# A change to a kernel

A Trainium2 kernel in raw Bass. Each change is traced through the code before it is run; then its result is given, and at the end why.

## The inputs

From the reference program:

~~~python
D_MODEL = 1024
BATCH = 1
SEQ = 2048
DEPTH = 2
CHUNK = 64
D_MIX = D_MODEL
HEAD_DIM = 64
ATT_WIDTH = D_MIX // 2
ATT_HEADS = ATT_WIDTH // HEAD_DIM
ATT_KV_HEADS = ATT_HEADS // 4
ATT_GROUP = ATT_HEADS // ATT_KV_HEADS
KV_WIDTH = ATT_KV_HEADS * HEAD_DIM
WINDOW = 128
WINDOW_CHUNKS = WINDOW // CHUNK
POOL_WIDTH = D_MIX // 4
POOL_WINDOWS = (2, 4, 8, 16)
POOL_GROUPS = len(POOL_WINDOWS)
POOL_GROUP_DIM = POOL_WIDTH // POOL_GROUPS
RET_WIDTH = D_MIX // 4
RET_HEADS = RET_WIDTH // HEAD_DIM
ROPE_BASE = 10000.0
IN_SIZES = (ATT_WIDTH, KV_WIDTH, KV_WIDTH, POOL_WIDTH, RET_WIDTH, RET_WIDTH, RET_WIDTH, RET_WIDTH)
D_IN = sum(IN_SIZES)
IN_SPLITS = [int(s) for s in np.cumsum(IN_SIZES)[:-1]]
N_EXPERTS = 32
N_EXPERT_GROUPS = 8
EXPERTS_PER_GROUP = N_EXPERTS // N_EXPERT_GROUPS
TOP_K = 2
D_EXPERT = D_MODEL // 2
EPS = 1e-6
kernel_name = "hybrid_swa_pool_retention_grouped_moe"
_drawn_inputs = setup_inputs
def setup_inputs(seed: int = 0) -> dict:
    key = jax.random.key(seed)
    ks = jax.random.split(key, 16)
    f32 = jnp.float32
    n = lambda k, shape, sc: jax.random.normal(k, shape, f32) * sc
    return {
        "x": n(ks[0], (BATCH, SEQ, D_MODEL), 1.0),
        "norm_mix": 1.0 + n(ks[1], (DEPTH, D_MODEL), 0.1),
        "w_in": n(ks[2], (DEPTH, D_MODEL, D_IN), D_MODEL ** -0.5),
        "q_norm": 1.0 + n(ks[3], (DEPTH, HEAD_DIM), 0.1),
        "k_norm": 1.0 + n(ks[4], (DEPTH, HEAD_DIM), 0.1),
        "sinks": n(ks[5], (DEPTH, ATT_HEADS), 0.5),
        "pool_w": n(ks[6], (DEPTH, POOL_GROUPS, POOL_GROUP_DIM, POOL_GROUP_DIM), POOL_GROUP_DIM ** -0.5),
        "pool_scale": 1.0 + n(ks[7], (DEPTH, POOL_WIDTH), 0.1),
        "w_out": n(ks[8], (DEPTH, D_MIX, D_MODEL), 0.5 * D_MIX ** -0.5),
        "norm_ffn": 1.0 + n(ks[9], (DEPTH, D_MODEL), 0.1),
        "router_w": n(ks[10], (D_MODEL, N_EXPERTS), D_MODEL ** -0.5),
        "router_b": n(ks[11], (N_EXPERTS,), 0.01),
        "w_gate": n(ks[12], (DEPTH, N_EXPERTS, D_MODEL, D_EXPERT), D_MODEL ** -0.5),
        "w_up": n(ks[13], (DEPTH, N_EXPERTS, D_MODEL, D_EXPERT), D_MODEL ** -0.5),
        "w_down": n(ks[14], (DEPTH, N_EXPERTS, D_EXPERT, D_MODEL), 0.5 * D_EXPERT ** -0.5),
    }
def setup_inputs(seed=0):
    import zlib
    import numpy as np
    out = dict(_drawn_inputs(seed))
    spreads = {}
    factors = {'sinks': 6.636}
    for name, (base, spread) in spreads.items():
        noise = np.random.default_rng([zlib.crc32(name.encode()), seed]).standard_normal(out[name].shape)
        drawn = base * np.exp(spread * noise) if base else spread * noise
        out[name] = __import__('jax').numpy.asarray(drawn.astype(out[name].dtype))
    for name, factor in factors.items():
        out[name] = (out[name] * factor).astype(out[name].dtype)
    return out
~~~

## The kernel

This version passes the check below. Parts that the changes do not touch are left out, as marked.

~~~python
from contextlib import ExitStack
import numpy as np
import concourse.bass as bass
from concourse import mybir
P = 128
SEQ, D, DEPTH = 2048, 1024, 2
TILES = SEQ // P
DC = D // P
DIN = 2048
HD = 64
QW, KVW, UW, RW = 512, 128, 256, 256
Q0, K0, V0 = 0, QW, QW + KVW
U0 = V0 + KVW
RQ0 = U0 + UW
RV0, RG0 = RQ0 + 2 * RW, RQ0 + 3 * RW
NE, DE = 32, 512
# ... lines 17 to 38 left out
FACTORED = range(2, 14)
PRODS = 4 * WHOLE + 7 * len(FACTORED) + 4
ACT_OUTS = 4 * WHOLE + 4 * len(FACTORED) + 4
DVE_OUTS = 3 * len(FACTORED)
SLOTS = 4
FACTORED_BLOCKS = 7 * len(FACTORED)
# ... lines 45 to 108 left out
def small_parameters(norm_mix, norm_ffn, q_norm, k_norm, sinks, pool_w, pool_scale, router_w, router_b):
    both = lambda a: np.concatenate([a, a], 1)[:, :, None]
# ... lines 111 to 117 left out
    router = np.broadcast_to(by_quarters(router_w, 0).reshape(1, P, DC * NE), (DEPTH, P, DC * NE))
    bias = np.broadcast_to(router_b.reshape(1, 1, NE), (DEPTH, P, NE))
    return np.ascontiguousarray(np.concatenate(
        [np.repeat(norm_mix.reshape(DEPTH, 4, PIECE), 32, 1), per_chunk(norm_ffn), both(q_norm), both(k_norm), heads, maps,
         per_chunk(pool_scale), router, bias, by_quarters(norm_ffn, 1).reshape(DEPTH, P, DC)], 2))
def program(nc, x, small, w_in, w_out, w_gate, w_up, w_down, consts_d, rot_d, pads_d, out):
# ... lines 124 to 128 left out
    with ExitStack() as ctx:
# ... lines 130 to 133 left out
        bank = [ctx.enter_context(nc.psum_tensor(f"bank{i}", [P, 512], F32)) for i in range(8)]
        bA, bB, bC, bD, bE, bF, bIP0, bIP1 = bank
# ... lines 136 to 140 left out
        ident, before, ones, causal = (const(n) for n in ("ident", "before", "ones", "causal"))
# ... lines 142 to 187 left out
        ring = [wts[:, 2048 * k:2048 * k + 2048].rearrange("p (d c) -> p d c", d=4) for k in range(SLOTS)]
# ... lines 189 to 209 left out
        raw_uT, uT, sums, sums2 = (part("mix", 2 * (P + n)).rearrange("p (j n) -> p j n", j=2) for n in (0, 16, 16, 16))
# ... lines 211 to 235 left out
        ring_full = [sem(f"ring_full{k}") for k in range(SLOTS)]
        made_ready, made_stored = sem("made_ready"), [sem(f"made_stored{k}") for k in range(3)]
        prod_done, act_out, dve_out = sem("prod_done"), sem("act_out"), sem("dve_out")
# ... lines 239 to 255 left out
        neg_max, exp_done, probs_ready = sem("neg_max"), sem("exp_done"), sem("probs_ready")
        inner_ready, pe_h2T, h2T_ready, pe_router = sem("inner_ready"), sem("pe_h2T"), sem("h2T_ready"), sem("pe_router")
        pe_ykv, kvd_read, ysq_ready, z_ready = sem("pe_ykv"), sem("kvd_read"), sem("ysq_ready"), sem("z_ready")
        exp_gate, silu_ready, yc_ready = sem("exp_gate"), sem("silu_ready"), sem("yc_ready")
        pe_pT, pT_ready, maps_ready, pe_fold, fold_ready = sem("pe_pT"), sem("pT_ready"), sem("maps_ready"), sem("pe_fold"), sem("fold_ready")
        pe_uT, uT_ready, pool_ready = sem("pe_uT"), sem("uT_ready"), sem("pool_ready")
# ... lines 262 to 265 left out
        parts_read, exp_router, picks_ready, pe_rank = sem("parts_read"), sem("exp_router"), sem("picks_ready"), sem("pe_rank")
# ... lines 267 to 277 left out
        def gu_at(f, k, w):
            n = 2 * f + k
            return (bC, bD, bE)[n // 3][:, (n % 3) * w:(n % 3) * w + w]
# ... lines 281 to 294 left out
        def wait_alone(e, s, value):
            e.wait_ge(s, value)
            e.sem_inc(passed, 1)
# ... lines 298 to 304 left out
        def prod_of(l, s, j):
            return l * PRODS + 4 * WHOLE + (s - 2) * 7 + j + 1
# ... lines 307 to 318 left out
        def rows_of(t):
            return proj[0 if t == TILES - 1 else t % 4]
        def columns(t, n):
            return rows_of(t)[:, 512 * n:512 * n + 512]
# ... lines 323 to 328 left out
        def slot_full(l, k):
            return l * (BLOCKS // SLOTS * 16) + (k // SLOTS + 1) * 16
# ... lines 331 to 343 left out
        def _(e):
# ... lines 345 to 347 left out
            with e.Fori(0, DEPTH) as l:
# ... lines 349 to 398 left out
                def load_block(k):
                    j = k % 7
                    if k >= FACTORED_BLOCKS:
                        n, d = (k - FACTORED_BLOCKS) // 2, 4 * ((k - FACTORED_BLOCKS) % 2)
                    else:
                        n, d = 2 * (k // 7 % 2) + (j == 5), 4 * (j in (1, 5))
                    if k < FACTORED_BLOCKS and j in (2, 3, 4, 6):
                        i = k // 7 % 2 * 4 + {4: 0, 3: 1, 2: 2, 6: 3}[j]
                        src = wt[i * P:i * P + P, :]
                    else:
                        src = w_in[bass.ds(l, 1), n, :, d * 512:(d + 4) * 512].rearrange("o p c -> p (o c)")
                    e.dma_start(ring[k % SLOTS].rearrange("p d c -> p (d c)"), src).then_inc(ring_full[k % SLOTS], 16)
# ... lines 411 to 413 left out
                    e.dma_start(out[rows(s - 1), :], xr[1 - b]).then_inc(x_stored, 16)
                    if s < TILES - 1:
                        if s > 1:
                            wait_alone(e, h2T_ready, t0 - 1)
                        wait_alone(e, x_stored, t0 * 16)
                        for a in range(4):
                            e.dma_start(hq[32 * a:32 * a + 32, :].rearrange("p (g c) -> p g c", g=4),
                                        out[rows(s - 1), PIECE * a:PIECE * a + PIECE].rearrange("(g s) c -> s g c", g=4)).then_inc(hq_full, 16)
                def step(s, b, front, back, tail):
                    t0 = l * TILES + s
                    if s == TILES:
                        wait_alone(e, slots_written, (t0 - 2) * 32)
                        wait_alone(e, chosen_ready, l + 1)
                        chosen0 = e.value_load(chosen[0:1, 0:1], min_val=0, max_val=NE - 1)
                        e.dma_start(tab[:, 0, 0, :], table[bass.ds(e.snap(chosen0 * STRIDE), P), :]).then_inc(early_in, 16)
# ... lines 429 to 434 stand in the diff
                            wait_alone(e, rows0_in, h0 + 16)
                        e.dma_start(hrows[rows(s - 2), :], h2n if s <= TILES else hq).then_inc(h_stored, 16)
                    if front:
                        if tail:
                            wait_alone(e, rope_ready, t0 - 1)
                        e.dma_start(rt[b].rearrange("p n h d -> p (n h d)"), rot_d[rows(s), :]).then_inc(rt_full[b], 16)
                        if s == 0:
                            wait_alone(e, hT_ready, t0 + 1)
                            load_pieces(1)
                            load_x(xr[b], xr_full[b], s)
                            load_rest()
                            wait_alone(e, hT_ready, t0 + 2)
                            load_pieces(2)
                            for i in range(4):
                                store_made(i)
                            wait_alone(e, hT_ready, t0 + 3)
                            load_pieces(3)
                            for i in range(4, 8):
                                store_made(i)
                            clear()
                        if tail:
                            wait_alone(e, x_stored, (t0 - 1) * 16)
                            load_x(xr[b], xr_full[b], s)
                    if s == 1:
                        for k, n in enumerate((2, 3, 3)):
                            wait_alone(e, made_stored[k], (l + 1) * n * 16)
                        wait_alone(e, prod_done, whole_prod(l, 2, 1))
                        for k in range(SLOTS):
                            load_block(k)
# ... lines 464 to 470 stand in the diff
                        for n in range(2):
                            wait_alone(e, prod_done, whole_prod(l, TILES - 1, n))
                            for k in range(2):
                                load_block(FACTORED_BLOCKS + SLOTS + 2 * n + k)
                    if s + 4 < TILES:
                        wait_alone(e, hT_ready, t0 + 4)
                        load_pieces(s + 4)
                    if back and s != TILES - 1:
                        store_x(s, b)
                def load_weights(i, b, n=None):
                    for g in range(2):
                        for k, w in enumerate((w_gate, w_up)):
                            src = w[bass.ds(l, 1), bass.ds(i, 1), :, :].rearrange("o u (p d) f -> p (o u d) f", d=DC)
                            e.dma_start(wexp[:, b, g, k * 2048:(k + 1) * 2048].rearrange("p (d f) -> p d f", d=4),
                                        src[:, 4 * g:4 * g + 4, :]).then_inc(w_full[g][b], 16)
# ... lines 486 to 539 left out
        def _(e):
# ... lines 541 to 561 left out
            with e.Fori(0, DEPTH) as l:
                def step(s, b, front, back, tail):
                    t0 = l * TILES + s
                    o = 1 - b
                    if back:
# ... lines 567 to 570 left out
                    if front:
                        wait_columns(lambda on, n: wait_alone(e, on, n), l, s, 2)
                        wait_alone(e, rt_full[b], half_count(l, s, b))
                        src = rows_of(s)[:, RQ0:RQ0 + 512].rearrange("p (h k d) -> p h k d", h=8, k=2)
                        dst = rk.rearrange("p (h k d) -> p h k d", h=8, k=2)
                        cos, sin = rt[b][:, 0], rt[b][:, 1]
                        if back:
# ... lines 578 to 586 left out
                        if back:
                            wait_alone(e, pe_pv, t0)
                        wait_columns(lambda on, n: wait_alone(e, on, n), l, s, 1)
                        e.tensor_copy(v0w[b][0:64, :], rows_of(s)[0:64, V0:V0 + KVW])
                        e.drain()
                        e.tensor_copy(v0w[o][64:128, :], rows_of(s)[64:128, V0:V0 + KVW]).then_inc(vw_ready, 1)
# ... lines 593 to 598 left out
                        wait_alone(e, uT_ready, t0 + 1)
                        e.tensor_copy(uT[:, :, 16:], raw_uT)
# ... lines 601 to 626 left out
                    if tail:
# ... lines 628 to 699 left out
        def _(e):
# ... lines 701 to 706 left out
            with e.Fori(0, DEPTH) as l:
                a(warm[:, :], cst[:, 0:1], ACT.Copy)
# ... lines 709 to 717 left out
                def whole_columns(t, n):
                    e.wait_ge(prod_done, whole_prod(l, t, n))
                    a(columns(t, n), bIP[n % 2][:, :], ACT.Copy).then_inc(act_out, 1)
                def partial_columns(s, i):
                    n = 2 * (s % 2)
                    t, u = pair_of(s)
                    e.wait_ge(prod_done, prod_of(l, s, (0, 2, 4, 5)[i]))
                    a((columns(t, n), columns(u, n), columns(u, n + 1), columns(t, n + 1))[i], bIP0[:, :], ACT.Copy).then_inc(act_out, 1)
                def folded(j):
                    e.wait_ge(pe_fold, l * 2 + j + 1)
                    for k in range(2):
                        a(wout[:, 4 + j, 512 * k:512 * k + 512], (bC, bD, bE, bF)[2 * j + k][:, :], ACT.Copy)
                    e.drain().then_inc(fold_ready, 1)
                def step(s, b, front, back, tail):
# ... lines 732 to 750 left out
                    if back:
                        e.wait_ge(pe_qkrT, t0)
                        for g in range(2):
                            a(qT[:, g].rearrange("p c j n -> p j c n"),
                              bC[:, 256 * g:256 * g + 256].rearrange("p (j c n) -> p j c n", j=2, c=2), ACT.Copy, scale=qgs[:, 0:1])
                        a(kTr[:, :, :, o], bD[:, 0:256].rearrange("p (g c n) -> p g c n", g=2, c=2), ACT.Copy,
                          scale=kg).then_inc(qkT_ready, 1)
                        wait_columns(e.wait_ge, l, s - 1, 3)
                        a(eg, rows_of(s - 1)[:, RG0:RG0 + RW], ACT.Exp, scale=-1.0).then_inc(exp_gate, 1)
                    if s in FACTORED:
# ... lines 761 to 764 left out
                    if back:
                        e.wait_ge(neg_max, t0)
                        for k in range(2):
                            for g in range(4):
                                n = 4 * k + g
                                a(pr[:, k, g], (bC, bD)[k][:, g * P:(g + 1) * P], ACT.Exp, bias=stat[:, 16 + n:17 + n],
                                  scale=1.0, accum_out=stat[:, 24 + n:25 + n])
                        a(stat[:, 40:48], stat[:, 32:40], ACT.Exp).then_inc(exp_done, 1)
# ... lines 773 to 775 left out
                        whole_columns(TILES - 1, 2 * (s - TILES + 2))
                    def router_in():
                        e.wait_ge(pe_parts, t0 - 1)
                        a(logits4, bA[:, 0:P], ACT.Copy).then_inc(parts_read, 1)
                    def router():
                        e.wait_ge(r2_ready, t0 - 1)
                        e.wait_ge(pe_router, t0 - 1)
                        a(es, bA[:, 256:288], ACT.Exp, scale=stat[:, 1:2]).then_inc(exp_router, 1)
                    def sumsq_new(s, o):
                        e.wait_ge(x_new, (l * TILES + s) * 2)
                        a(squares, xr[o], ACT.Square, accum_out=stat[:, 4:5]).then_inc(sumsq_2, 1)
                    def h2T_in():
                        e.wait_ge(pe_h2T, l * 2 + s - TILES + 1)
                        a(h2T[:, 4:8], bB[:, :].rearrange("p (d n) -> p d n", d=4), ACT.Copy).then_inc(h2T_half, 1)
                        if s > TILES:
                            a(h2T[:, 0:4], bA[:, :].rearrange("p (d n) -> p d n", d=4), ACT.Copy)
# ... lines 792 to 804 stand in the diff
                        a(hq, own, ACT.Copy, scale=stat[:, 5:6]).then_inc(h2n_ready, 1)
                    if back:
                        e.wait_ge(pe_ykv, t0)
                        for k in range(2):
                            a(ysq[:, k], (bE, bF)[k][:, 256:384].rearrange("p (h e) -> p h e", h=2), ACT.Square)
                        e.drain().then_inc(ysq_ready, 1)
                    if front:
                        if s > 0:
# ... lines 813 to 820 stand in the diff
                        partial_columns(s, 3)
                    if back:
                        e.wait_ge(pe_pT, t0)
                        for k in range(2):
                            a(prT[:, k].rearrange("p g n -> p (g n)"), (bC, bD)[k][:, :], ACT.Copy)
                        e.drain().then_inc(pT_ready, 1)
                        if s + 3 < TILES:
                            sumsq_front(s + 3)
                        if s == TILES:
                            sumsq_new(TILES - 1, b)
                            h2T_in()
                    if s in (TILES - 2, TILES - 1):
                        whole_columns(TILES - 1, 2 * (s - TILES + 2) + 1)
                    if back:
                        e.wait_ge(pe_pv, t0)
                        a(mixT[:, 0:4].rearrange("p j n -> p (j n)"), bF[:, :], ACT.Copy).then_inc(attn_ready, 1)
                        e.wait_ge(pe_ycT, t0)
                        a(mixT[:, 6:8].rearrange("p j n -> p (j n)"), bE[:, 0:256], ACT.Copy).then_inc(ycT_ready, 1)
                        if s == 1:
                            whole_columns(2, 3)
                        if s == TILES:
                            router_in()
                            router()
                            e.wait_ge(h2n_ready, t0 - 1)
                            a(by_column[0].rearrange("p (d a i) -> p a d i", a=4, d=DC), h2n.rearrange("p (a d i) -> p a d i", a=4, d=DC),
                              ACT.Copy).then_inc(columns_ready, 1)
# ... lines 847 to 849 left out
                def rows0_in_columns(turn):
                    e.wait_ge(pe_rows0, turn + 1)
                    for d in range(4):
                        a(xT_at(0, P)[:, d], bC[:, d * P:(d + 1) * P], ACT.Copy, scale=gffn8[:, d:d + 1])
# ... lines 854 to 858 left out
                with e.Fori(0, R) as r:
# ... lines 860 to 863 left out
                    def y_scale(i, b):
                        if BY_ROWS[i]:
# ... lines 866 to 870 left out
                            for k in range(2):
# ... lines 872 to 875 left out
                                a(ysb[b][:, 512 * k:512 * k + 512], (bF, bIP0)[k][:, :], ACT.Copy,
# ... lines 877 to 880 left out
                        for g in range(GROUPS[i]):
                            y = ysb[b][:, g * PIECE:(g + 1) * PIECE]
                            a(y, y, ACT.Copy, scale=tab[:, i, g, 1:2].bitcast(F32)).then_inc(y_scaled, 1)
                    def expert(i, half, b, w):
# ... lines 885 to 889 left out
                        a(sgm[:, 0:2], bC[:, 0:3 * w].rearrange("p (k n) -> p k n", n=w)[:, 0::2], ACT.Silu).then_inc(silu_done, 1)
# ... lines 891 to 898 left out
        def _(e):
# ... lines 900 to 922 left out
                        v.scalar_tensor_tensor(out=t, in0=y, scalar=y, in1=half, op0=ALU.mult, op1=ALU.mult)
                    else:
                        v.tensor_tensor(t, y, y, ALU.mult)
                        e.drain()
                        v.scalar_tensor_tensor(out=t, in0=t, scalar=-0.5, in1=val, op0=ALU.mult, op1=ALU.mult)
                    e.drain()
                    v.scalar_tensor_tensor(out=dst if k == 2 else y, in0=t, scalar=1.5, in1=y, op0=ALU.add, op1=ALU.mult)
                    e.drain()
            def bc(ap, shape):
                return ap.to_broadcast(shape)
            e.wait_ge(consts_full, 16)
            with e.Fori(0, DEPTH) as l:
                e.wait_ge(par_full, (l + 1) * 16)
                v.tensor_tensor(rw, rw, bc(gffn8.unsqueeze(2), [P, DC, NE]), ALU.mult)
                v.tensor_tensor(pw, pw, bc(pscale.unsqueeze(2), [P, 2, P]), ALU.mult).then_inc(maps_ready, 1)
                v.tensor_scalar(qgs[:, :], qg, HD ** -0.5, None, ALU.mult)
# ... lines 939 to 951 stand in the diff
                    else:
                        pieces = xq.rearrange("p (g d n) -> p g d n", g=4, d=DC)
# ... lines 954 to 959 stand in the diff
                    b11, b21, b12, b22 = of[:, 0, 0:2048], of[:, 0, 2048:4096], of[:, 1, 0:2048], of[:, 1, 2048:4096]
                    if i == 0:
                        for q in range(4):
                            e.wait_ge(win0_full[q], (l + 1) * 16)
                        e.wait_ge(win_full[1], (l + 1) * 16)
                    if i == 4:
                        for n in (2, 3):
                            e.wait_ge(win_full[n], (l + 1) * 16)
                    k, before_it = ((0, None), (1, None), (2, None), (1, l * 48 + 16),
                                    (0, l * 32 + 16), (2, l * 48 + 16), (1, l * 48 + 32), (2, l * 48 + 32))[i]
                    if before_it is not None:
                        e.wait_ge(made_stored[k], before_it)
                    one, two = ((b12, b11), (b22, b12), (b22, made[0]), (b21, made[2]),
                                (b12, b11), (b22, b12), (b22, made[0]), (b21, made[1]))[i]
                    v.tensor_tensor(made[k], one, two, ALU.subtract)
                    e.drain().then_inc(made_ready, 1)
                def finish_columns(s, i):
# ... lines 977 to 980 left out
                    e.wait_ge(prod_done, prod_of(l, s, (1, 3, 6)[i]))
                    v.tensor_tensor(to, to, bIP1[:, :], ALU.add).then_inc(dve_out, 1)
                def qk_sums(s):
                    wait_columns(e.wait_ge, l, s, 0)
                    wait_columns(e.wait_ge, l, s, 1)
                    v.tensor_tensor(sq, rows_of(s)[:, 0:640], rows_of(s)[:, 0:640], ALU.mult)
# ... lines 987 to 990 left out
                def qk_scaled(s):
                    v.tensor_tensor(qn.rearrange("p (h d) -> p h d", h=8), rows_of(s)[:, 0:512].rearrange("p (h d) -> p h d", h=8),
                                    bc(stat[:, 52:60].unsqueeze(2), [P, 8, HD]), ALU.mult)
                    for k in range(2):
                        v.tensor_tensor(kn.rearrange("p (g k d) -> p g k d", g=2, k=2)[:, :, k],
                                        rows_of(s)[:, 512:640].rearrange("p (h d) -> p h d", h=2),
# ... lines 997 to 1010 left out
                def add_blocks(s):
                    ahead = (s + 1) // 2 % 2
                    e.wait_ge(prod_done, whole_prod(l, 2, 3) if s == 1 else prod_of(l, s, 5))
# ... lines 1014 to 1027 left out
                def step(s, b, front, back, tail):
                    t0 = l * TILES + s
                    o = 1 - b
                    def h2T_in():
# ... lines 1032 to 1034 left out
                        else:
                            e.wait_ge(pe_h2T, l * 2 + s - TILES + 1)
                            v.tensor_copy(h2T[:, 0:4], bA[:, :].rearrange("p (d n) -> p d n", d=4))
                        e.drain().then_inc(h2T_ready, 1)
                    if s == 0:
                        hT_of(0)
                        hT_of(1)
# ... lines 1042 to 1045 left out
                        hT_of(2)
                        for i in range(4, 8):
                            make(i)
                        hT_of(3)
# ... lines 1050 to 1052 left out
                    if back:
                        e.wait_ge(pe_qkrT, t0)
                        v.tensor_copy(rT.rearrange("p j n -> p (j n)"), bE[:, :]).then_inc(rT_ready, 1)
                    if s == TILES:
                        add_x(TILES - 1, b, 0)
                        place(l, TILES - 1, o, bA)
                    if front and back:
                        qk_sums(s)
                    if s in FACTORED:
                        finish_columns(s, 0)
                    if back:
# ... lines 1064 to 1069 left out
                        if isinstance(s, int) and s == 1:
                            for k in range(2):
                                v.memset((bC, bD)[k][:, :].rearrange("p (g c n) -> p g c n", g=2, c=2)[:, :, 0, 64:128], -3e38)
                            e.drain()
                        for k in range(2):
                            v.tensor_reduce(stat[:, 8 + 4 * k:12 + 4 * k], (bC, bD)[k][:, :].rearrange("p (g n) -> p g n", g=4),
# ... lines 1076 to 1082 left out
                    if tail and s != TILES:
                        if back:
# ... lines 1085 to 1091 left out
                    if back:
# ... lines 1093 to 1097 left out
                        v.tensor_tensor(sg, eg, rows_of(s - 1)[:, RG0:RG0 + RW], ALU.mult).then_inc(silu_ready, 1)
                        e.wait_ge(exp_done, t0)
# ... lines 1100 to 1105 left out
                    if front and back:
                        qk_scaled(s)
                    if back:
# ... lines 1109 to 1112 left out
                    if s in FACTORED:
                        finish_columns(s, 1)
                    if back:
                        e.wait_ge(ysq_ready, t0)
                        v.tensor_reduce(stat[:, 48:52], ysq.rearrange("p a j e -> p (a j) e"), X, ALU.add)
                        e.drain()
                        rstd(stat[:, 48:52], stat[:, 48:52], HD)
                        for k in range(2):
                            v.tensor_tensor(z[:, k], (bE, bF)[k][:, 256:384].rearrange("p (h e) -> p h e", h=2),
                                            bc(stat[:, 48 + 2 * k:50 + 2 * k].unsqueeze(2), [P, 2, HD]), ALU.mult)
                        e.drain().then_inc(z_ready, 1)
                    if s == TILES:
                        h2T_in()
                        norm_2(TILES - 1, b)
                    if tail and s < TILES:
                        route(l, s, b)
                    elif s > TILES:
                        pick_experts(l, s)
                    if s == TILES:
                        pick_experts(l, s)
# ... lines 1133 to 1142 stand in the diff
                        add_x(s, o, 1)
                        if s % 2 and s < 12:
                            add_blocks(s)
                        norm_2(s, o)
                    elif s == TILES:
                        add_x(s, o, 0)
                        add_x(s, o, 1)
                        weigh_experts()
                        place(l, s, b)
                    elif tail and not back:
                        place(l, s, b)
                def first_of(vals, width, top, hot, rev):
                    v.tensor_reduce(top, vals, X, ALU.max)
                    e.drain()
                    v.scalar_tensor_tensor(out=r32[:, 0:width], in0=vals, scalar=top, in1=rev, op0=ALU.is_equal, op1=ALU.mult)
                    e.drain()
# ... lines 1159 to 1210 left out
                def place(l, s, b, bank=bE):
                    t0 = l * TILES + s
                    def pay_in():
                        e.wait_ge(slots_free, t0 - 1)
                        v.tensor_scalar(pay[b][:, :].bitcast(F32).rearrange("p (k c) -> p k c", k=2)[:, :, 1], stat[:, 6:8],
                                        stat[:, 3:4], None, ALU.mult)
                        v.tensor_copy(pay[b][:, :].rearrange("p (k c) -> p k c", k=2)[:, :, 0], tok[:, :])
                        e.drain()
                    if s <= TILES:
                        pay_in()
                    e.wait_ge(pe_rank, t0 - 1)
                    v.tensor_tensor(slots, bank[:, 384:416], base[:, :], ALU.add)
                    e.drain()
                    if s == TILES + 1:
                        spot(1)
                    v.tensor_tensor(base[:, :], bank[:, 416:448], base[:, :], ALU.add)
                    v.tensor_tensor_reduce(junk, oh1, slots, 1.0, 0.0, ALU.mult, ALU.add, slotf[:, 0:1])
                    e.drain()
                    v.tensor_tensor_reduce(junk, oh2, slots, 1.0, 0.0, ALU.mult, ALU.add, slotf[:, 1:2])
                    e.drain().then_inc(rank_read, 1)
                    if s > TILES:
                        weigh_experts()
                        pay_in()
                    v.tensor_copy(sloti[b][:, :], slotf).then_inc(slots_ready, 1)
                    v.tensor_scalar(tok[:, :], tok[:, :], float(4 * P), None, ALU.add)
# ... lines 1236 to 1347 left out
        def _(e):
# ... lines 1349 to 1353 left out
            def tr(dst, src, m=P):
                return nc.tensor.transpose(dst, src, ident[0:m, 0:m])
# ... lines 1356 to 1359 left out
            with e.Fori(0, DEPTH) as l:
# ... lines 1361 to 1366 left out
                def step(s, b, front, back, tail):
# ... lines 1368 to 1370 left out
                    def whole(t, n, part=(0, DC)):
# ... lines 1372 to 1382 left out
                        for d in range(*part):
# ... lines 1384 to 1389 left out
                            else:
                                k = FACTORED_BLOCKS + 2 * n + d // 4
                                if d % 4 == 0:
                                    e.wait_ge(ring_full[k % SLOTS], slot_full(l, k))
                                weights = ring[k % SLOTS][:, d % 4]
                            i = mm(bIP[n % 2][:, :], hT[:, d], weights, start=(d == 0), stop=(d == DC - 1))
                        if part[1] == DC:
                            i.then_inc(prod_done, 1)
                    def factor(j):
# ... lines 1399 to 1417 left out
                        e.wait_ge(ring_full[k % SLOTS], slot_full(l, k))
                        top, low = by_d(blocks_12[pair % 2]), by_d(blocks_22[pair % 2])
                        own = (top[:, 0:4], top[:, 4:8], sums_of[1], sums_of[2], sums_of[0], sums_of[3], low)[j]
                        for d in range(4):
                            i = mm(bIP[j in (1, 3, 6)][:, :], own[:, d], ring[k % SLOTS][:, d], start=(d == 0 and j in (0, 1, 3)),
                                   stop=(d == 3), skip_group_check=True)
                        i.then_inc(prod_done, 1)
                    def fill(u):
                        if s == 1:
                            whole(2, u // 2, (u % 2 * 4, u % 2 * 4 + 4))
                        if s in FACTORED and u < 7:
                            factor(u)
                        if s in (TILES - 2, TILES - 1) and u in (0, 2, 3, 6):
                            m = (0, 2, 3, 6).index(u)
                            whole(TILES - 1, 2 * (s - TILES + 2) + m // 2, (m % 2 * 4, m % 2 * 4 + 4))
                    def sumsq(t):
                        e.wait_ge(sumsq_f, l * TILES + t + 1)
                        if t > 0:
                            e.wait_ge(hT_ready, l * TILES + t)
                        if back:
                            e.wait_ge(kvd_read, t0)
                        for a in range(4):
                            i = mm(bB[32 * a:32 * a + 32, 256:260], const("fold"), xss, start=True, stop=True)
                        i.then_inc(pe_sumsq, 1)
# ... lines 1442 to 1452 stand in the diff
                    def rank(t0, bank=bE):
                        e.wait_ge(picks_ready, t0 - 1)
                        mm(bank[:, 384:416], before, pick, start=True, stop=True)
                        mm(bank[:, 416:448], ones, pick, start=True, stop=True).then_inc(pe_rank, 1)
                    def h2T_turn(o):
                        for d in range(DC):
                            dst = (bA, bB)[d // 4][:, (d % 4) * P:(d % 4) * P + P]
                            for a in range(4):
                                at = a * PIECE + d * 32
                                i = mm(dst[32 * a:32 * a + 32], xr[o][:, at:at + 32], ident, start=True, stop=True)
                        i.then_inc(pe_h2T, 1)
                    def project(t1, o, k, part):
                        for n in range(*part):
                            d = (4, 5, 0, 1, 2, 3, 6, 7)[n]
                            if n == 0:
                                e.wait_ge(wout_full, (l + 1) * 16)
                                wait_alone(e, pool_ready, t1)
                            if n == 2:
                                e.wait_ge(attn_ready, t1)
                            if n == 6:
                                e.wait_ge(ycT_ready, t1)
                            i = mm(bIP[k][:, :], dT[o][:, d - 4] if d in (4, 5) else mixT[:, d],
                                   wout[:, d, 512 * k:512 * k + 512], start=(n == 0), stop=(n == DC - 1))
                        if part[1] == DC:
# ... lines 1477 to 1484 stand in the diff
                            i = mm(bA[32 * (d % 4):32 * (d % 4) + 32, 0:P], rw[:, d], h2T[:, d], start=(d < 4), stop=(d >= 4))
                        i.then_inc(pe_parts, 1)
                    def router_fold():
                        e.wait_ge(parts_read, t0 - 1)
                        mm(bA[:, 256:288], logits4, const("fold"), start=True, stop=True).then_inc(pe_router, 1)
                    if s == TILES:
                        e.wait_ge(act_out, whole_out(l, TILES - 1, 2))
                        project(t0 - 1, b, 0, (0, DC))
                        e.wait_ge(kvd_read, t0 - 1)
                        rank(t0 - 1, bA)
# ... lines 1495 to 1501 stand in the diff
                        if tail:
                            e.wait_ge(rank_read, t0 - 2 if s == TILES else t0 - 1)
                        e.wait_ge(qk_ready, t0)
                        for j in range(4):
                            tr(bC[:, j * P:(j + 1) * P], qn[:, j * P:(j + 1) * P])
                        for g in range(2):
                            tr(bD[:, g * P:(g + 1) * P], kn[:, g * P:(g + 1) * P])
                        e.wait_ge(rope_ready, t0)
                        for j in range(4):
                            i = tr(bE[:, j * P:(j + 1) * P], rk[:, j * P:(j + 1) * P])
                        i.then_inc(pe_qkrT, 1)
                    def fold(j):
                        e.wait_ge(wout_full, (l + 1) * 16)
                        e.wait_ge(maps_ready, l + 1)
                        for k in range(2):
                            i = mm((bC, bD, bE, bF)[2 * j + k][:, :], pw[:, j], wout[:, 4 + j, 512 * k:512 * k + 512], start=True, stop=True)
                        i.then_inc(pe_fold, 1)
                    if s == 0:
# ... lines 1520 to 1532 left out
                        u_turn()
                        whole(1, 3)
                        sumsq(3)
                    fill(0)
                    fill(1)
                    if s == TILES:
                        project(t0 - 1, b, 1, (0, 4))
                    if back:
                        e.wait_ge(qkT_ready, t0)
                        for g in range(2):
                            for c in range(2):
                                for a in range(2):
# ... lines 1545 to 1547 left out
                                    dst = (bC, bD)[a]
# ... lines 1549 to 1557 left out
                        e.wait_ge(rT_ready, t0)
                        for j in range(2):
                            for a in range(2):
                                ph = slice(64 * a, 64 * a + 64)
                                mm((bE, bF)[a][:, j * P:(j + 1) * P], rT[ph, 2 + j], rT[ph, j], start=True, stop=True)
                        for j in range(2):
                            for a in range(2):
                                ph = slice(64 * a, 64 * a + 64)
                                i = mm(y_at(a, j), rT[ph, j], state[o][ph, j], start=False, stop=False, skip_group_check=True)
                        i.then_inc(pe_scores, 1)
                    if s == TILES:
                        project(t0 - 1, b, 1, (4, DC))
                    if tail and not back:
                        e.wait_ge(x_new, (t0 - 1) * 2)
                        e.wait_ge(kvd_read, t0 - 1)
                        h2T_turn(b)
# ... lines 1574 to 1586 stand in the diff
                            ph = slice(64 * (h % 2), 64 * (h % 2) + 64)
                            mm(bB[ph, 64 * (h // 2):64 * (h // 2) + 64], rk[:, 256 + 64 * h:320 + 64 * h],
                               rv[:, 64 * h:64 * h + 64], start=True, stop=True)
                        e.wait_ge(inner_ready, t0)
                        for a in range(2):
                            for j in range(2):
# ... lines 1593 to 1598 stand in the diff
                            project(t0, o, k, (0, 2))
                        e.wait_ge(rank_read, t0 - 1)
                        e.wait_ge(kvd_read, t0)
                        h2T_turn(b)
# ... lines 1603 to 1608 stand in the diff
                        i.then_inc(pe_pT, 1)
                    fill(6)
                    if back:
                        e.wait_ge(pT_ready, t0)
                        e.wait_ge(vw_ready, t0)
                        e.wait_ge(z_ready, t0)
                        for g in range(2):
                            for c in range(2):
                                for a in range(2):
                                    ph = slice(64 * a, 64 * a + 64)
                                    val = (v0w[o] if c == 0 else rows_of(s - 1)[:, V0:V0 + KVW])[:, 64 * g:64 * g + 64]
                                    dst = bF[ph, :].rearrange("p (j n) -> p j n", j=4)[:, 2 * g:2 * g + 2, 64 * c:64 * c + 64]
                                    i = mm(dst, val, prT[:, a, 2 * g + c], start=True, stop=True)
                        i.then_inc(pe_pv, 1)
                        e.wait_ge(yc_ready, t0)
                        for j in range(2):
                            i = tr(bE[:, j * P:(j + 1) * P], yc[:, j * P:(j + 1) * P])
                        i.then_inc(pe_ycT, 1)
                    fill(7)
                    if back and s + 3 < TILES:
                        sumsq(s + 3)
                    if back and s < TILES - 1:
                        for k in range(2):
                            if s == 1:
                                e.wait_ge(act_out, whole_out(l, 2, 2 + k))
                            elif s in FACTORED:
# ... lines 1635 to 1638 left out
                            if k == 0 and tail:
                                rank(t0)
                    elif s == TILES:
# ... lines 1642 to 1644 left out
                        router_fold()
                        project(t0, o, 1, (2, DC))
                        rank(t0)
                    elif tail:
                        if not back:
# ... lines 1650 to 1657 left out
                def rows_turn(turn):
                    wait_alone(e, rows0_in, turn * 16 + 16)
                    for d in range(DC):
                        dst = (bC, bIP1)[d // 4][:, d % 4 * P:d % 4 * P + P]
# ... lines 1662 to 1666 left out
                def add_spots(k):
                    e.wait_ge(columns_ready, l * 2 + k + 1)
                    e.wait_ge(spots_ready, l * 2 + k + 1)
                    for d in range(DC):
                        j = mm((bC, bIP1)[d // 4][:, d % 4 * P:d % 4 * P + P], by_column[k][:, d * P:d * P + P], spots[k], start=False, stop=True, skip_group_check=True)
# ... lines 1672 to 1677 left out
                def turn_of(h, turn):
# ... lines 1679 to 1724 left out
                turn_of(e.snap(halves), e.snap(turns))(0, 0, 0, WIDTHS[0])
                R = read_rounds(e, l)
                with e.Fori(0, R) as r:
                    h, turn = e.snap(halves), e.snap(turns)
                    expert = turn_of(h, turn)
# ... lines 1730 to 1745 left out
    arrays.update((name, by_quarters(inputs[name], 2)) for name in ("w_gate", "w_up"))
# ... lines 1747 to 1755 left out
~~~

## The check

Each version is built for the chip and then run in the instruction-level simulator with its race detector on. The run must end, and the outputs must be finite and agree with the reference within bounds. A version can fail by a data race, a semaphore race, a deadlock, NaN or inf, wrong values, a read of memory that it has not written, or a refusal by the build. The simulator fills memory that was never written with NaN and refuses most reads of bytes that still belong to an earlier tile.

## Change 1, to the kernel above

~~~diff
--- before.py
+++ after.py
@@ -429,6 +429,9 @@
                         wait_alone(e, prod_done, (l + 1) * PRODS)
                         load_weights(chosen0, 0)
                         store_x(TILES - 1, 1 - b)
+                    if s in FACTORED:
+                        wait_alone(e, prod_done, prod_of(l, s, 0))
+                        load_block((s - 2) * 7 + SLOTS)
                     if tail:
                         wait_alone(e, h2n_ready, t0 - 1)
                         if s == TILES:
@@ -464,7 +467,7 @@
                         wait_alone(e, prod_done, whole_prod(l, 2, 3))
                         load_x(xr[b], xr_full[b], s)
                     if s in FACTORED:
-                        for j in range(7):
+                        for j in range(1, 7):
                             wait_alone(e, prod_done, prod_of(l, s, j))
                             load_block((s - 2) * 7 + j + SLOTS)
                     if s == TILES - 2:
@@ -792,13 +795,12 @@
                             e.drain().then_inc(h2T_ready, 1)
                     if tail and not back:
                         h2T_in()
-                    if tail and s != TILES:
-                        router_in()
                     if s in FACTORED:
                         partial_columns(s, 2)
                     if tail and s != TILES:
+                        router_in()
+                    if tail and not back:
                         router()
-                    if tail and not back:
                         own = xr[1 - TILES % 2]
                         a(by_column[1].rearrange("p (d a i) -> p a d i", a=4, d=DC), own.rearrange("p (a d i) -> p a d i", a=4, d=DC),
                           ACT.Copy, scale=stat[:, 5:6]).then_inc(columns_ready, 1)
@@ -813,8 +815,10 @@
                             e.wait_ge(pool_ready, t0)
                         e.wait_ge(pe_uT, t0 + 1)
                         for k in range(2):
-                            i = a(raw_uT[:, k], bA[:, 128 + 256 * k:256 + 256 * k], ACT.Copy)
+                            i = a(raw_uT[:, k], bC[:, P * k:P * k + P], ACT.Copy)
                         i.then_inc(uT_ready, 1)
+                    if tail and back and s != TILES:
+                        router()
                     if s == 1:
                         whole_columns(2, 2)
                     if s in FACTORED:
@@ -939,13 +943,14 @@
                 v.tensor_copy(base[:, :], const("slot0"))
                 v.memset(state[0], 0.0)
                 e.drain()
-                def hT_of(t):
+                def norm_of(t):
                     e.wait_ge(pe_sumsq, l * TILES + t + 1)
                     rstd(rfq, bB[:, 256:260], D)
                     for g in range(4):
                         piece_of = xq[:, PIECE * g:PIECE * g + PIECE]
                         v.scalar_tensor_tensor(out=piece_of, in0=piece_of, scalar=rfq[:, g:g + 1], in1=gmix, op0=ALU.mult, op1=ALU.mult)
                     e.drain()
+                def turn_of(t):
                     if t < WHOLE or t % 2:
                         to = whole_hT(t) if t < WHOLE else blocks_12[(t - 1) // 2 % 2]
                         v.transpose(to.rearrange("p (d g n) -> p g d n", d=DC, g=4), xq)
@@ -954,6 +959,9 @@
                         for k, to in enumerate((block_21, blocks_22[(t - 1) // 2 % 2])):
                             v.transpose(to.rearrange("p (d g n) -> p g d n", d=4, g=4), pieces[:, :, 4 * k:4 * k + 4])
                     e.drain().then_inc(hT_ready, 1)
+                def hT_of(t):
+                    norm_of(t)
+                    turn_of(t)
                 e.wait_ge(x_adds, e.snap(halves) * 2 + 1)
                 def make(i):
                     of = win[:, 2 * (i // 4):2 * (i // 4) + 2].rearrange("p n d c -> p n (d c)")
@@ -1133,10 +1141,12 @@
                     if s in FACTORED:
                         finish_columns(s, 2)
                     if s > 0 and s + 3 < TILES:
-                        hT_of(s + 3)
+                        norm_of(s + 3)
+                    if back and tail and s < TILES - 1:
+                        place(l, s, b)
+                    if s > 0 and s + 3 < TILES:
+                        turn_of(s + 3)
                     if back and s < TILES - 1:
-                        if tail:
-                            place(l, s, b)
                         add_x(s, o, 0)
                         if s == TILES - 2:
                             choose()
@@ -1442,11 +1452,11 @@
                     def u_turn():
                         wait_columns(e.wait_ge, l, s, 1)
                         if s > 0:
-                            e.wait_ge(uT_ready, t0)
-                        if tail:
-                            e.wait_ge(parts_read, t0 - 1)
+                            e.wait_ge(exp_done, t0)
+                        else:
+                            e.wait_ge(fold_ready, l * 2 + 2)
                         for k in range(2):
-                            i = tr(bA[:, 128 + 256 * k:256 + 256 * k], rows_of(s)[:, U0 + P * k:U0 + P * k + P])
+                            i = tr(bC[:, P * k:P * k + P], rows_of(s)[:, U0 + P * k:U0 + P * k + P])
                         i.then_inc(pe_uT, 1)
                     def y_at(a, j):
                         return (bE, bF)[a][:, 256 + 64 * j:320 + 64 * j]
@@ -1477,8 +1487,6 @@
                             i.then_inc(pe_oproj, 1)
                     def router_parts():
                         e.wait_ge(h2T_ready, t0 - 1)
-                        if s < TILES:
-                            e.wait_ge(uT_ready, t0)
                         if s >= TILES:
                             e.wait_ge(h2T_half, l * 2 + s - TILES + 1)
                         for d in range(DC):
@@ -1495,7 +1503,7 @@
                         e.wait_ge(act_out, whole_out(l, TILES - 1, 3))
                     if back:
                         if first:
-                            e.wait_ge(fold_ready, l * 2 + 2)
+                            e.wait_ge(uT_ready, t0)
                         if not first:
                             e.wait_ge(pT_ready, t0 - 1)
                             e.wait_ge(ycT_ready, t0 - 1)
@@ -1574,13 +1582,9 @@
                         mm(bF[:, 0:P], ones, causal, start=True, stop=True).then_inc(pe_numbers, 1)
                     fill(2)
                     fill(3)
+                    fill(4)
                     if tail and s != TILES:
                         router_parts()
-                    fill(4)
-                    if front and back:
-                        u_turn()
-                    if tail and s != TILES:
-                        router_fold()
                     if back:
                         rv = rows_of(s - 1)[:, RV0:RV0 + RW]
                         for h in range(4):
@@ -1593,6 +1597,10 @@
                                 hh = 2 * j + a
                                 i = mm(y_at(a, j), iT[:, hh], rv[:, 64 * hh:64 * hh + 64], start=False, stop=True, skip_group_check=True)
                         i.then_inc(pe_ykv, 1)
+                    if front and back:
+                        u_turn()
+                    if tail and s != TILES:
+                        router_fold()
                     if s == TILES:
                         for k in range(2):
                             e.wait_ge(x_new, (t0 - 2) * 2 + k + 1)
@@ -1603,6 +1611,8 @@
                     fill(5)
                     if back:
                         e.wait_ge(probs_ready, t0)
+                        if front:
+                            e.wait_ge(uT_ready, t0 + 1)
                         for a in range(2):
                             for g in range(4):
                                 i = tr((bC, bD)[a][:, g * P:(g + 1) * P], pr[:, a, g])
~~~

### Trace

1. Hunks in order.
- SP: the block load after product 0 moves ahead of the `h2n_ready` wait; the later loop becomes `range(1, 7)`. Touches `ring`, `ring_full`, `prod_done`.
- ACT: `router_in()` goes after `partial_columns(s, 2)`; `router()` goes after the `raw_uT` copy when `back`. Touches bA, `parts_read`, `exp_router`.
- ACT: `raw_uT` is read from bC columns 0:256, not bA.
- DVE: `hT_of` splits into `norm_of` and `turn_of`; `place` goes between them.
- PE: `u_turn` writes bC, waits on `exp_done` (or `fold_ready` at s=0), and runs after the ykv products.
- PE: `router_parts` loses its `uT_ready` wait and follows `fill(4)`; `router_fold` follows `u_turn`.
- PE: the `first` wait becomes `uT_ready, t0`; the pT transposes gain `uT_ready, t0 + 1`.

2. SP at s=2. Product 0 consumes block 0 in slot 0, and `load_block(4)` refills slot 0 after `prod_of(l, 2, 0)`. The loop continues with 5 to 10. At s=3, j=0 gives `load_block(11)`, then 12 to 17. At s=13 the early load is block 81 and the rest are 82 to 87. The sequence is unbroken and each slot still sees its loads in block order. Each load still waits for the product that frees its slot.

3. Can the early SP wait close a cycle? PE reaches `fill(0)` of step s after `rank_read, t0 - 1`, `qk_ready, t0` and `rope_ready, t0`, all products of step s-1. `rt` for step s-1 was issued in SP's step s-1, and `load_pieces(s + 4)` means tile 4 was requested in step 0, before factor 0 of step 2. The stores and loads SP now delays belong to step s and feed later work. No cycle shows in the printed lines; most of the waits inside `factor` are left out.

4. New use of bC, middle step s=5, l=0, t0=5. The bank holds scores. DVE reads them for `neg_max`; ACT then reads them in four of the eight `ACT.Exp` instructions, and `exp_done` rises to 5 on a later ACT instruction. ACT is strict FIFO, so the score reads precede it. PE's `e.wait_ge(exp_done, t0)` needs exactly 5, since one increment comes per back step (s=1..16). DVE's reads are ordered through `neg_max`. The write to bC is closed on that side.

5. Who touches bC next? ACT reads `bC[:, P * k:P * k + P]` after `pe_uT, t0 + 1` and raises `uT_ready` to 6. PE meanwhile does `router_fold` in bA and `fill(5)` in bIP0, neither in bC. Then `e.wait_ge(uT_ready, t0 + 1)` asks for 6 before the pT transposes overwrite bC. Without that line ACT's read and PE's write would collide; with it they do not. The ranges agree on both sides: columns 0:128 and 128:256. Transposes overwrite and no accumulation group is open in bC here, so cleared has_written bits cost nothing.

6. Is anything in bC still needed when `u_turn` overwrites it? After the exponentials the probabilities live in `pr`, in SBUF. The ykv products go to bB, bE and bF. Nothing reads scores later.

7. First trips. At s=0 `u_turn` waits for `fold_ready, l * 2 + 2`. That is raised by ACT's `folded(1)` after reading bE and bF; `folded(0)` read bC. Would PE wait before it has issued the folds? The PE lines after `u_turn` at s=0 show no fold, so both calls must lie in the omitted lines just before it. On ACT, `folded` must precede its wait on `pe_uT, 1`; the printed lines after that wait hold no call in `step`, and lines 732 to 750 are left out. A deadlock would follow if it were placed in 847 to 849, which cannot be read here.

8. At s=1 the `first` wait is `uT_ready, t0`, value 1 for l=0 and 17 for l=1, which is step 0's copy. It protects bC before the `qn` transposes. The dropped `fold_ready` wait is still in force for bD, bE and bF, because PE passed it in step 0 in program order. At s=2 and later, `pT_ready, t0 - 1` protects bC, and step s-1's `uT_ready` was already waited for before its pT transposes.

9. bA after the removal. `router_parts` writes columns 0:128. Previously ACT's uT read was the hazard; it is gone. Another reader is ACT's `router()` of step s-1, at columns 256:288, now later in its step. PE's `rank` at the end of step s-1 waits for `picks_ready`, and DVE picks only after the exponential read the bank. So s=3's write follows s=2's read. For step 15, `rank(t0 - 1, bA)` at s=16 waits for `picks_ready` at t0 - 2 = 14, step 15's count. `h2T_turn` comes after that.

10. In the same step: ACT reads parts, raises `parts_read`, and `router_fold` waits for `parts_read, t0 - 1` before writing bA. ACT's `router` waits for `pe_router`. At s=17, not back, `router_in` then `router` follow `h2T_in` as before.

11. Order across engines, s=5. PE: factors 2, 3, 4, parts, ykv, u_turn, fold, factor 5. ACT: exponentials, partial 2 (needs product 4), `router_in` (parts), ysq (ykv), uT copy, `router` (fold), partial 3 (product 5). The two lists match. DVE's `ysq_ready` wait precedes `route`, and ACT gives it before `router`. ACT's `pool_ready, t0` is GpSimd's work of step s-1, so `exp_router` hangs on nothing from this step's pool. DVE supplies `inner_ready` before it asks for `ysq_ready`; the exact place of its normal `h2T_in` is left out, though it appears tied to the tail block ahead of that.

12. Does later `u_turn` read stale or replaced `proj`? It reads columns 768:1024 of `rows_of(s)`, chunk 1. If pairs are (3,4) at s=2,3 and (5,6) at s=4,5, as the counts suggest, row 1 of tile 5 is rewritten for tile 9 at s=8. The read at s=5 ends well before, because ACT waits for `pe_uT` in step 5.

13. DVE. `norm_of(s + 3)` consumes `rfq` fully and drains. `place` waits for `pe_rank, t0 - 1`; PE gets to `rank(t0)` through `sumsq(s + 3)`, which needs `hT_ready` of tile s+2, finished in step s-1, and through `project`, whose printed waits are pool, attention and ycT. None needs `turn_of(s + 3)`. `xq` is refilled only after `hT_ready`, raised by `turn_of`, so `place` in between cannot lose it. `place` names neither `xq` nor `rfq`. For s=13 and 14 both halves are skipped and `place` still runs; s=15 keeps its placement at s=16. The name `turn_of` also exists in PE's block, a separate function, so it does not bind here.

14. Late reads of `stat[:, 1:2]` and `logits4`. DVE's next `norm_2` follows `route`, which needs this `router`'s result, so the scale is not overwritten early. `logits4` of step s is rewritten after ACT waited for `pe_router` of step s-1.

15. Weighing. No fault follows from the printed lines. The riskiest new access is the uT transposes into bC, between the score reads and the pT transposes; it is closed by `e.wait_ge(exp_done, t0)` in front and `e.wait_ge(uT_ready, t0 + 1)` behind. What remains is a hang from the unseen place of `folded`, or of an unseen wait. The forecast is a pass.

Verdict before the run: it passes the check (chance of passing: 85 in 100).

### Result

The version passed the check. It also gave the right result on a Trainium2 chip.

## Why change 1 passed

A near version failed with a data race:

~~~text
PsumBankConflict: PSUM bank conflict (core 0): Activation READ(bank0) and the earlier PE WRITE(bank0) both use PSUM bank 0, partitions 0-31, and nothing orders them: the earlier instruction is PE instruction #299 and engine Activation is only synchronized with PE instructions through #298.
Prior Instruction I-14273 :  PE Matmult wait:S[parts_read]>=R[PE_tmp_13843] out=[dt.float32@bank0_set+256:[[512, 128], [1, 32]]] in=[dt.float32@cst_set+548:[[822, 128], [1, 32]], dt.float32@arena_set+22248:[[25792, 128], [1, 128]]] start_tensor_calc=True stop_tensor_calc=True tile_size=(128, 128) tile_position=(0, 0)  update:S[pe_router]++1
[cut]
~~~

From that version to this one:

~~~diff
--- before.py
+++ after.py
@@ -816,5 +816,5 @@
                         e.wait_ge(pe_uT, t0 + 1)
                         for k in range(2):
-                            i = a(raw_uT[:, k], bA[:, 128 + 256 * k:256 + 256 * k], ACT.Copy)
+                            i = a(raw_uT[:, k], bC[:, P * k:P * k + P], ACT.Copy)
                         i.then_inc(uT_ready, 1)
                     if tail and back and s != TILES:
@@ -1453,9 +1453,9 @@
                         wait_columns(e.wait_ge, l, s, 1)
                         if s > 0:
-                            e.wait_ge(uT_ready, t0)
-                        if tail:
-                            e.wait_ge(parts_read, t0 - 1)
+                            e.wait_ge(exp_done, t0)
+                        else:
+                            e.wait_ge(fold_ready, l * 2 + 2)
                         for k in range(2):
-                            i = tr(bA[:, 128 + 256 * k:256 + 256 * k], rows_of(s)[:, U0 + P * k:U0 + P * k + P])
+                            i = tr(bC[:, P * k:P * k + P], rows_of(s)[:, U0 + P * k:U0 + P * k + P])
                         i.then_inc(pe_uT, 1)
                     def y_at(a, j):
@@ -1488,6 +1488,4 @@
                     def router_parts():
                         e.wait_ge(h2T_ready, t0 - 1)
-                        if s < TILES:
-                            e.wait_ge(uT_ready, t0)
                         if s >= TILES:
                             e.wait_ge(h2T_half, l * 2 + s - TILES + 1)
@@ -1506,5 +1504,5 @@
                     if back:
                         if first:
-                            e.wait_ge(fold_ready, l * 2 + 2)
+                            e.wait_ge(uT_ready, t0)
                         if not first:
                             e.wait_ge(pT_ready, t0 - 1)
@@ -1614,4 +1612,6 @@
                     if back:
                         e.wait_ge(probs_ready, t0)
+                        if front:
+                            e.wait_ge(uT_ready, t0 + 1)
                         for a in range(2):
                             for g in range(4):
~~~

The riskiest point is ACT's `raw_uT` copy. `router()` now comes after it, so ACT no longer waits for `pe_router` before the copy. PE issues `router_fold()` straight after `u_turn()`, gated only by `parts_read`, which ACT raised earlier.

In the near version both used bA. The message names the PE Matmult that waits on `parts_read`, writes bank0+256 and increments `pe_router`: the fold, #299. ACT was ordered only through #298. The ACT reader is not named; it is likely the copy `bA[:, 128 + 256 * k:256 + 256 * k]`, released by `pe_uT`. In the kernel before change 1, `router()` ran before the copy, and its `e.wait_ge(pe_router, t0 - 1)` ordered the fold.

This version reads `bC[:, P * k:P * k + P]`, so fold and copy use different banks. The shared use of bC is closed in front by `e.wait_ge(exp_done, t0)` (at s=0 by `fold_ready, l * 2 + 2`) and behind by `e.wait_ge(uT_ready, t0 + 1)` before the pT transposes; at s=1 `uT_ready, t0` guards the `qn` transposes.

The rule is the PSUM skill page's, and the message shows it enforced: two engines must be ordered per bank and quadrant, not per address. No run of a version with bC but without these waits is shown.

The trace in hindsight. The forecast was right. Steps 4 and 5 decided it: they bracket the new bC use on both sides and note that `router_fold` stays in bA while ACT reads bC. The trace did not spell out that moving `router()` had removed the `pe_router` ordering from the copy. Step 13's list of the printed waits in `project` is incomplete: it omits `e.wait_ge(wout_full, (l + 1) * 16)`, which does not depend on `turn_of(s + 3)` either, so its conclusion stands. Step 7 left open where `folded` is called, step 12 took the pairing of tiles from counts, and steps 9 and 14 leaned on the left-out body of `route`; step 11 left the place of DVE's normal `h2T_in` open. The pass settles the hang doubts of steps 7 and 11, and the chip run also gave the right result.

To carry over. When a PSUM read is moved ahead of a semaphore wait on the same engine, check which other writes to that bank the wait was ordering, including writes to different columns. If the read then moves to another bank, check the last reader before it and the next writer after it there.
